# A change to a kernel

A Trainium2 kernel in raw Bass. Each change is traced through the code before it is run; then its result is given, and at the end why.

## The inputs

From the reference program:

~~~python
D_MODEL = 1024
BATCH = 1
SEQ = 1024
DEPTH = 1
DEC_BATCH = 1
DEC_SEQ = 32
PAST_LEN = 128
CHUNK = 64
Q_BLOCK = 128
T_BLOCK = 256
N_MEM = 256
EPS = 1e-6
NEG_INF = -1e30
MLA_HEADS = 8
MLA_Q_LORA = 384
MLA_KV_LORA = 256
MLA_NOPE = 64
MLA_ROPE = 32
MLA_V = 64
ROPE_THETA = 10000.0
MLA_SCALE = (MLA_NOPE + MLA_ROPE) ** -0.5
DIFF_HEADS = 8
DIFF_DH = 32
DIFF_V = 2 * DIFF_DH
DIFF_SCALE = DIFF_DH ** -0.5
MEM_HEADS = 4
MEM_DH = 128
MEM_SCALE = MEM_DH ** -0.5
PEER_HEADS = 8
PEER_NKEYS = 128
PEER_EXPERTS = PEER_NKEYS * PEER_NKEYS
PEER_DKEY = 256
PEER_HALF = PEER_DKEY // 2
PEER_TOPK = 16
BR_A = MLA_HEADS * MLA_V
BR_B = DIFF_HEADS * DIFF_V
BR_M = MEM_HEADS * MEM_DH
IN_SIZES = (MLA_Q_LORA, MLA_KV_LORA, MLA_ROPE, DIFF_HEADS * 2 * DIFF_DH, DIFF_HEADS * 2 * DIFF_DH, BR_B, BR_M)
IN_WIDTH = MLA_Q_LORA + MLA_KV_LORA + MLA_ROPE + 3 * DIFF_HEADS * 2 * DIFF_DH + BR_M
kernel_name = "streaming_hybrid_mla_diffattn_peer_step"
~~~

The reference program's inputs, by name, type and shape:

~~~text
x_prompt: float32 [1, 1024, 1024]
x_sample: float32 [1, 32, 1024]
cache_mla_ckv: float32 [1, 1, 128, 256]
cache_mla_krope: float32 [1, 1, 128, 32]
cache_diff_k: float32 [1, 1, 128, 8, 64]
cache_diff_v: float32 [1, 1, 128, 8, 64]
cache_mem_k: float32 [1, 1, 256, 4, 128]
cache_mem_v: float32 [1, 1, 256, 4, 128]
mem_prompt: float32 [1, 256, 1024]
norm_mix: float32 [1, 1024]
w_in: float32 [1, 1024, 2720]
mla_q_norm: float32 [1, 384]
w_uq: float32 [1, 384, 768]
mla_kv_norm: float32 [1, 256]
w_uk: float32 [1, 256, 512]
w_uv: float32 [1, 256, 512]
diff_lq1: float32 [1, 32]
diff_lk1: float32 [1, 32]
diff_lq2: float32 [1, 32]
diff_lk2: float32 [1, 32]
diff_subln: float32 [1, 64]
norm_mem: float32 [1, 1024]
w_mem_kv: float32 [1, 1024, 1024]
w_br_a: float32 [1, 512, 1024]
w_br_b: float32 [1, 512, 1024]
w_br_m: float32 [1, 512, 1024]
w_gate: float32 [1, 1024, 3072]
b_gate: float32 [1, 3072]
w_o: float32 [1, 1024, 1024]
norm_ffn: float32 [1, 1024]
peer_wq: float32 [1, 1024, 2048]
peer_subkeys: float32 [1, 8, 2, 128, 128]
peer_u: float32 [1, 16384, 1024]
peer_v: float32 [1, 16384, 1024]
norm_final: float32 [1024]
~~~

## The kernel

This version passes the check below. Parts that the changes do not touch are left out, as marked.

~~~python
from contextlib import ExitStack
import numpy as np
import concourse.bass as bass
from concourse import mybir
F32 = mybir.dt.float32
I32 = mybir.dt.int32
U32 = mybir.dt.uint32
ALU = mybir.AluOpType
ACT = mybir.ActivationFunctionType
AX = mybir.AxisListType.X
P = 128
D = 1024
DC = D // P
SEQ, DEC, PAST = 1024, 32, 128
TOK = SEQ + DEC
TILES = -(-TOK // P)
# ... lines 17 to 22 left out
HEADS = 8
NOPE, ROPE, VD = 64, 32, 64
QK = NOPE + ROPE
Q_LORA, KV_LORA = 384, 256
BR = 512
DDH = 32
MEM_HEADS, MDH = 4, 128
MLA_SCALE = QK ** -0.5
DIFF_SCALE = DDH ** -0.5
# ... lines 32 to 38 stand in the diff
IN_W = Z_CUTS[-1]
def until(eng, sem, value, passed):
    eng.wait_ge(sem, value)
    if not isinstance(value, int):
        eng.sem_inc(passed, 1)
# ... lines 44 to 48 left out
def tools(nc, ctx, tag):
    sems = []
    ctx.callback(clear, nc, sems)
    def sb(name, shape, dt=F32):
        return ctx.enter_context(nc.sbuf_tensor(f"{tag}_{name}", shape, dt))
    def psum(name, shape):
        return ctx.enter_context(nc.psum_tensor(f"{tag}_{name}", shape, F32))
    def sem(name):
# ... lines 57 to 72 stand in the diff
    pool.affine_select(out=ident[:, :], in_=ident[:, :], compare_op=ALU.not_equal, fill=1.0, base=0,
                       pattern=[[-1, P]], channel_multiplier=1).then_inc(made, 1)
def project_inputs(nc, a, s):
    MMS, TURNS = 10, 11
    with ExitStack() as ctx:
        sb, psum, sem = tools(nc, ctx, "A")
# ... lines 79 to 133 left out
        def _(sp):
            for w, name in ((g_mix, "norm_mix"), (g_q, "mla_q_norm"), (g_kv, "mla_kv_norm")):
                sp.dma_start(w[:, :], a[name].to_broadcast(list(w.shape))).then_inc(gains, 16)
            w_view = a["w_in"].rearrange("(c p) n -> p c n", p=P)
            for i, (lo, hi) in enumerate(Z_COLS):
                sp.dma_start(w_in[:, :, lo:hi], w_view[:, :, lo:hi]).then_inc(w_z[i], 16)
# ... lines 140 to 169 left out
            sp.wait_ge(v_out, 16 * TILES)
            sp.wait_ge(kv_out, 32 * TILES)
            for i in range(2):
                sp.wait_ge(h_out[i], 16 * ((TILES + 1 - i) // 2))
                sp.wait_ge(d_out[i], 32 * ((TILES + 1 - i) // 2))
            for q in t_out.values():
                sp.wait_ge(q, 16 * TILES)
        @block.tensor
        def _(pe):
            def turn(n, bank, blocks, top):
# ... lines 180 to 183 left out
                last.then_inc(turned, 1)
            def product(n, bank, lhs, w, lo, hi):
# ... lines 186 to 190 left out
                last.then_inc(mm_done, 1)
# ... lines 192 to 371 left out
def cached_and_memory_keys(nc, a, s):
    with ExitStack() as ctx:
# ... lines 374 to 429 left out
        def _(pe):
            count = {"turn": 0, "mm": 0}
            def turn(blocks, top=P):
# ... lines 433 to 437 left out
                last.then_inc(turned, 1)
                count["turn"] += 1
            def product(lhs, w, lo):
# ... lines 441 to 446 left out
                last.then_inc(mm_done, 1)
# ... lines 448 to 522 left out
KEY_TILES = SEQ // P
SAMPLE_KEYS = PAST + DEC
LAM_INIT = 0.8 - 0.6
PAIRS = HEADS // 2
ALIBI_STEP = 2.0 ** (-8.0 * 2 / HEADS)
class Span:
    def __init__(self, tiles, groups):
        self.tiles = tiles
        self.lo = tiles[0] * P
        self.hi = min(TOK, (tiles[-1] + 1) * P)
        self.n = self.hi - self.lo
        self.groups = groups
        self.width = self.n // groups
# ... lines 536 to 543 stand in the diff
        for u in range(heads):
            for t in span.tiles:
                keys = MEM if kind == "mem" else (t + 1) * P if t < KEY_TILES else SAMPLE_KEYS
                jobs.append((kind, u, t, keys, slot, group))
# ... lines 548 to 554 stand in the diff
    JOBS = len(jobs)
    NT = len(span.tiles)
# ... lines 557 to 559 left out
    LAST = {k: max(i for i, j in enumerate(jobs) if j[0] == k) for k in ("mla", "diff", "mem")}
    WIDTH = {"mla": VD, "diff": VD, "mem": MDH}
    def done(g, per, n):
        return g * per + (per + n + 1)
    with ExitStack() as ctx:
        sb, psum, sem = tools(nc, ctx, tag)
# ... lines 566 to 594 left out
        steps, dist = shifted_s[0][:, :].bitcast(I32), probs[0]
        K_IN = 48 if span.sample else 16
# ... lines 597 to 602 left out
        mixed, turned, t_copied = sem("mixed"), sem("turned"), sem("t_copied")
# ... lines 604 to 619 stand in the diff
            for i, name in enumerate(("diff_lq1", "diff_lk1", "diff_lq2", "diff_lk2")):
                sp.dma_start(lam_in[:, i, :], a[name].to_broadcast([P, DDH])).then_inc(small_in, 16)
            sp.dma_start(subln[:, :], a["diff_subln"].to_broadcast([P, VD])).then_inc(small_in, 16)
            def tiles(src):
                return src.rearrange("(t p) n -> p t n", p=P)
            def load_keys(buf, top_row, src, c, signal):
                view = src.rearrange("c p n -> p c n")[:, bass.ds(c, 1), :]
                parts = [(0, 0, span.keys)] + [(SEQ, CACHE, PAST), (SEQ + PAST, SEQ, DEC)] * span.sample
                for lo, src_lo, n in parts:
                    sp.dma_start(buf[0:top_row, lo:lo + n].unsqueeze(1), view[:, :, src_lo:src_lo + n]).then_inc(signal, 16)
            def load_values(buf, rows, cache, g, signal):
                cols = bass.ds(g * P, P)
                sp.dma_start(buf[:, 0:span.keys // P, :], tiles(rows[0:span.keys, :])[:, :, cols]).then_inc(signal, 16)
                if span.sample:
# ... lines 634 to 640 stand in the diff
                    view = s["qT"].rearrange("c p n -> p c n")[:, bass.ds(g * 2 + u, 1), q_cols]
                    sp.dma_start(q_mla[u][0:QK, :].unsqueeze(1), view).then_inc(in_mla[u], 16)
                    load_keys(k_mla[u], QK, s["kT"], g * 2 + u, in_mla[u])
                until(sp, pv_done, done(g, JOBS, LAST["mla"] - JOBS), passed)
                load_values(v_mla, s["vm"], s["vm"][CACHE:CACHE + PAST, :], g, in_vmla)
                until(sp, pv_done, done(g, JOBS, LAST["diff"] - JOBS), passed)
                sp.dma_start(q_diff[:, :].unsqueeze(1), s["dqT"].rearrange("c p n -> p c n")[:, bass.ds(g, 1), q_cols]).then_inc(in_diff, 16)
                load_keys(k_diff, P, s["dkT"], g, in_diff)
                load_values(v_diff, s["dv"], a["cache_diff_v"], g, in_diff)
                until(sp, pv_done, done(g, JOBS, LAST["mem"] - JOBS), passed)
                sp.dma_start(q_mem[:, :].unsqueeze(1), s["mqT"].rearrange("c p n -> p c n")[:, bass.ds(g, 1), q_cols]).then_inc(in_mem, 16)
                for m, v in enumerate((s["mv"], a["cache_mem_v"])[0:MEMS]):
                    sp.dma_start(k_mem[:, m, :].unsqueeze(1), s["mkT"][m].rearrange("h p n -> p h n")[:, bass.ds(g, 1), :]).then_inc(in_mem, 16)
                    sp.dma_start(v_mem[:, m, :, :], tiles(v)[:, :, bass.ds(g * P, P)]).then_inc(in_mem, 16)
            loop(sp, loads)
        @block.gpsimd
        def _(pool):
# ... lines 658 to 666 stand in the diff
                if k < 2:
                    until(pe, exped, done(g, SLOTS, -1), passed)
                elif 2 * NT <= k - 2 < 6 * NT:
# ... lines 670 to 672 left out
            def scores(g, i):
                kind, u, t, keys, slot, _ = jobs[i]
                if t == span.tiles[0]:
                    per, signal = {"mla": (16 + K_IN, in_mla[u]), "diff": (16 + K_IN + K_IN, in_diff),
# ... lines 677 to 679 left out
                lo = 0 if t < KEY_TILES else SEQ
                for m in range(2 if kind == "diff" else 1):
                    free_slot(g, slot + m)
                    out = ps_s[(slot + m) % 2]
                    for c in range(0, keys, 512):
# ... lines 685 to 687 left out
                        elif kind == "diff":
                            part = slice(DDH * (2 * u + m), DDH * (2 * u + m + 1))
# ... lines 690 to 692 left out
                        last = pe.matmul(out[:, c:c + n], lhs, rhs, start=True, stop=True)
                    last.then_inc(scored, 1)
            def bank_free(g, n):
                until(pe, t_copied, done(g, TURNS, n - BANKS if n >= BANKS else -1), passed)
            def turn(g, i):
# ... lines 698 to 702 left out
                for n, c in enumerate(range(0, keys, BLOCKS * P)):
# ... lines 704 to 707 left out
                    last.then_inc(turned, 1)
            def weigh(g, i):
# ... lines 710 to 715 left out
                for b in range(blocks):
# ... lines 717 to 722 left out
                    last = pe.matmul(ps_o[i % BANKS][:, 0:WIDTH[kind]], pT[i % 2][0:w, b * P:(b + 1) * P], v,
                                     start=(b == 0), stop=(b == blocks - 1))
                last.then_inc(pv_done, 1)
            def turn_o(g):
                for n, kind in enumerate(("mla", "diff", "mem")):
# ... lines 728 to 731 left out
                    for c in range(O_GROUPS):
                        group = GROUPS + O_GROUPS * n + c
                        bank_free(g, group)
                        for b in range(BLOCKS * c, min(BLOCKS * c + BLOCKS, NT)):
                            last = pe.transpose(ps_t[group % BANKS][:, (b - BLOCKS * c) * P:(b - BLOCKS * c + 1) * P], o[kind][:, b, :], ident[:, :])
                        last.then_inc(turned, 1)
            pe.wait_ge(made, 2)
            pe.sem_inc(scored, SLOTS)
# ... lines 740 to 754 stand in the diff
                turn_o(g)
            loop(pe, pair)
        @block.scalar
        def _(act):
# ... lines 759 to 766 left out
            def copy(g, i):
                _, _, _, keys, _, group = jobs[i]
                until(act, pv_done, done(g, JOBS, i - 2 if i >= 2 else -1), passed)
                for n, c in enumerate(range(0, keys, BLOCKS * P)):
# ... lines 771 to 773 left out
                    if full:
                        last = act.activation(pT[i % 2][:, c:c + full], bank[:, 0:full], ACT.Copy)
                    if (keys - c) % P and keys - c < BLOCKS * P:
                        w = (keys - c) % P
                        last = act.activation(pT[i % 2][0:w, c + full:c + full + P], bank[0:w, full:full + P], ACT.Copy)
                    last.then_inc(t_copied, 1)
            act.wait_ge(iota_done, 1)
            act.activation(dist[:, :], steps, ACT.Abs).then_inc(dist_done, 1)
            act.wait_ge(lam_summed, 1)
            act.activation(lam_exp[:, :], lam_sum[:, :], ACT.Exp).then_inc(lam_exped, 1)
            act.sem_inc(exped, SLOTS)
            act.sem_inc(t_copied, TURNS)
# ... lines 786 to 803 stand in the diff
                        group = GROUPS + O_GROUPS * n + c
                        until(act, turned, done(g, TURNS, group), passed)
                        k = min(BLOCKS, NT - BLOCKS * c)
                        act.activation(oT[kind][:, BLOCKS * c:BLOCKS * c + k, :].rearrange("p t n -> p (t n)"),
                                       ps_t[group % BANKS][:, 0:k * P], ACT.Copy).then_inc(t_copied, 1)
                    until(act, t_copied, done(g, TURNS, group), passed)
                    view = s["oT"].rearrange("c p n -> p c n")[:, bass.ds(g + PAIRS * n, 1), span.lo:span.lo + NT * P]
                    act.dma_start(view, oT[kind][:, :, :].rearrange("p t n -> p (t n)").unsqueeze(1)).then_inc(oT_out, 16)
            loop(act, pair)
            act.wait_ge(oT_out, 48 * (PAIRS + 1))
        @block.vector
        def _(dve):
            def maximum(g, i):
# ... lines 817 to 819 left out
                if kind == "diff":
                    for m in range(2):
                        if m:
                            until(dve, scored, done(g, SLOTS, slot + 1), passed)
                        lo = D - P - t * P if t < KEY_TILES else D - P - PAST
# ... lines 825 to 862 left out
            def norm_o(g):
                until(dve, o_roots, g + 2, passed)
                dve.reciprocal(o_rs[:, :], o_root[:, :])
                dve.drain()
                n = 2 * NT
                dve.tensor_tensor(o_sq[:, :, :], heads_view, o_rs[:, :].unsqueeze(2).to_broadcast([P, n, VD]), ALU.mult)
                dve.drain()
                dve.tensor_tensor(heads_view, o_sq[:, :, :], g_o[:, :].unsqueeze(1).to_broadcast([P, n, VD]), ALU.mult).then_inc(o_normed, 1)
# ... lines 871 to 884 left out
            dve.sem_inc(shifted, 2 * MIXES)
            dve.sem_inc(maxed, JOBS)
            dve.sem_inc(mixed, MIXES)
            dve.sem_inc(o_taken, JOBS)
# ... lines 889 to 903 stand in the diff
                        square_o()
                        for u in range(2):
# ... lines 906 to 918 stand in the diff
    n_iter = DC // 2
    def done(g, n):
        return g * UNITS + (UNITS + n + 1)
    with ExitStack() as ctx:
        sb, psum, sem = tools(nc, ctx, tag)
        hT, oT = sb("hT", [P, DC, span.n]), sb("oT", [P, BRANCHES * 4, span.n])
# ... lines 925 to 928 left out
        part, acc = sb("part", [P, GROUP]), sb("acc", [P, GROUP])
# ... lines 930 to 935 left out
        block = ctx.enter_context(nc.Block())
        def loop(eng, body):
            if ex:
                for g in range(n_iter):
                    body(g)
            else:
# ... lines 942 to 949 stand in the diff
                e = bass.ds(g * (2 * P) + par * P, P)
                for b in range(BRANCHES):
                    w = a["w_gate"][:, b * D:(b + 1) * D].rearrange("(c p) n -> p c n", p=P)
                    sp.dma_start(w_gate[par][:, b, :, :], w[:, :, e]).then_inc(w_ready[par], 16)
                for b, name in enumerate(("w_br_a", "w_br_b", "w_br_m")):
                    w = a[name].rearrange("(c p) n -> p c n", p=P)
                    sp.dma_start(w_br[par][:, b, :, :], w[:, :, e]).then_inc(w_ready[par], 16)
            def loads(g):
                for par in range(2):
                    until(sp, projected, done(g, (par + 1) * HALF - 1 - UNITS), passed)
                    load_weights(g, par)
            loop(sp, loads)
        @block.gpsimd
# ... lines 963 to 969 stand in the diff
            pe.wait_ge(h_in, 16)
            pe.wait_ge(o_in, 16)
            def blocks(g):
                for n in range(UNITS):
# ... lines 974 to 981 left out
                    for c in range(4):
                        last = pe.matmul(ps_b[n % 2][:, 0:GROUP], w_br[par][:, b, c, :], oT[:, 4 * b + c, tok], start=(c == 0), stop=(c == 3))
                    last.then_inc(projected, 1)
# ... lines 985 to 987 left out
        def _(act):
            act.dma_start(hT[:, :, :], s["hT"].rearrange("c p n -> p c n")[:, :, span.lo:span.hi]).then_inc(h_in, 16)
            act.dma_start(oT[:, :, :], s["oT"].rearrange("c p n -> p c n")[:, :, span.lo:span.hi]).then_inc(o_in, 16)
            act.wait_ge(b_in, 16)
            act.sem_inc(opened, UNITS)
# ... lines 993 to 1003 left out
        def _(dve):
            dve.sem_inc(gated, UNITS)
# ... lines 1006 to 1018 left out
def project_out(nc, a, s, mergedT, h2T, span, tag, ex=None, tile=None, heads=None):
    rows, NT = span.rows, len(span.tiles)
    with ExitStack() as ctx:
        sb, psum, sem = tools(nc, ctx, tag)
# ... lines 1023 to 1027 left out
        h2 = [sb(f"h2{i}", [P, D]) for i in range(2)]
        ms, root, rs = sb("ms", [P, 2]), sb("root", [P, 2]), sb("rs", [P, 2])
        ps_o = [psum(f"out{i}", [P, D]) for i in range(2)]
        ps_t = [psum(f"turn{i}", [P, 512]) for i in range(2)]
        made, w_in, g_in = sem("identity"), sem("w_in"), sem("g_in")
        x_in = [sem(f"x_in{i}") for i in range(2)]
# ... lines 1034 to 1040 stand in the diff
            make_identity(pool, ident, made)
            if ex:
                ex.pool_tile(pool, tile, heads)
        @block.sync
        def _(sp):
# ... lines 1046 to 1048 left out
            sp.dma_start(g_ffn[:, :], a["norm_ffn"].to_broadcast([P, D])).then_inc(g_in, 16)
# ... lines 1050 to 1054 left out
            for t in range(NT):
                if t >= 2:
                    sp.wait_ge(added, t - 1)
                sp.dma_start(xt[t % 2][0:rows[t], :], a["x_all"][span.lo + t * P:span.lo + t * P + rows[t], :]).then_inc(x_in[t % 2], 16)
# ... lines 1059 to 1064 left out
        def _(pe):
            def project(t):
# ... lines 1067 to 1069 left out
                for i in range(2):
                    for c in range(DC):
                        last = pe.matmul(ps_o[t % 2][0:r, 512 * i:512 * i + 512], mergedT[:, c, t * P:t * P + r],
                                         w_o[:, c, 512 * i:512 * i + 512], start=(c == 0), stop=(c == DC - 1))
                last.then_inc(projected, 1)
# ... lines 1075 to 1077 left out
            for t in range(NT):
# ... lines 1079 to 1082 left out
                for i in range(2):
                    if t or i >= 2:
                        pe.wait_ge(t_copied, 2 * t + i - 1)
                    for b in range(4):
# ... lines 1087 to 1093 stand in the diff
                act.wait_ge(squares, t + 1)
                act.activation(root[0:rows[t], t % 2:t % 2 + 1], ms[0:rows[t], t % 2:t % 2 + 1], ACT.Sqrt).then_inc(roots, 1)
            for t in range(NT):
                take_root(t)
                r = rows[t]
                for i in range(2):
# ... lines 1100 to 1106 stand in the diff
            for t in range(NT):
                r, p = rows[t], t % 2
# ... lines 1109 to 1115 left out
                dve.tensor_tensor_reduce(out=h2[p][0:r, :], in0=x1[p][0:r, :], in1=x1[p][0:r, :], scale=1.0 / D, scalar=EPS,
                                         op0=ALU.mult, op1=ALU.add, accum_out=ms[0:r, p:p + 1]).then_inc(squares, 1)
                dve.drain()
                dve.wait_ge(roots, t + 1)
                dve.reciprocal(rs[0:r, p:p + 1], root[0:r, p:p + 1])
# ... lines 1121 to 1127 stand in the diff
    SETS = 2 * HALF
    SCORES = 2 * NT
    n_iter = HEADS // 2
    def done(g, per, n):
        return g * per + (per + n + 1)
    with ExitStack() as ctx:
        sb, psum, sem = tools(nc, ctx, tag)
# ... lines 1135 to 1149 left out
        def loop(eng, body):
            if ex:
                for g in range(n_iter):
                    body(g)
            else:
# ... lines 1155 to 1162 stand in the diff
                w = a["peer_wq"].rearrange("(c p) n -> p c n", p=P)
# ... lines 1164 to 1175 left out
        def _(pe):
            pe.sem_inc(scored, SCORES)
            def head_pair(g):
                for par in range(2):
                    until(pe, w_ready[par], g * 32 + 32, passed)
                    for i in range(HALF):
                        n, j, t = par * HALF + i, i // span.groups, i % span.groups
                        until(pe, q_copied, done(g, SETS, n - 2), passed)
                        for c in range(DC):
                            last = pe.matmul(ps_q[n % 2][:, 0:GROUP], w_q[par][:, c, j * P:(j + 1) * P],
                                             h2T[:, c, t * GROUP:(t + 1) * GROUP], start=(c == 0), stop=(c == DC - 1))
                        last.then_inc(queried, 1)
                        experts_beside("pe", pe, g, n)
                    until(pe, q_copied, done(g, SETS, par * HALF + HALF - 1), passed)
                    for t in range(NT):
                        n = par * NT + t
                        until(pe, s_copied, done(g, SCORES, n - 2), passed)
                        for j in range(2):
                            last = pe.matmul(ps_s[n % 2][0:rows[t], j * P:(j + 1) * P], qT[par][:, j, t * P:t * P + rows[t]],
                                             skT[par][:, j, :], start=True, stop=True)
                        last.then_inc(scored, 1)
            loop(pe, head_pair)
        @block.scalar
        def _(act):
            act.sem_inc(q_copied, SETS)
            for i in range(2):
                act.sem_inc(sc_out[i], 16 * (1 + span.sample))
# ... lines 1203 to 1218 left out
            for i in range(2):
                act.wait_ge(sc_out[i], 16 * (1 + span.sample) * (n_iter + 1))
        @block.vector
        def _(dve):
            dve.sem_inc(s_copied, SCORES)
            def head_pair(g):
                for par in range(2):
                    for i in range(HALF):
                        experts_beside("dve", dve, g, par * HALF + i)
                    per = 16 * (1 + span.sample)
# ... lines 1229 to 1235 left out
PACK = P // DEC
PROMPT_GROUPS = KEY_TILES * HEADS
# ... lines 1238 to 1246 stand in the diff
class Experts:
    def __init__(self, nc, ctx, a, s):
        self.nc, self.a, self.s = nc, a, s
        sb, psum, sem = tools(nc, ctx, "G")
# ... lines 1251 to 1262 left out
        self.part, self.partf = sb("part", [P, 2, TOPK], U32), sb("partf", [P, 2, TOPK])
# ... lines 1264 to 1286 left out
        self.diag_made, self.weighed, self.added = sem("diag_made"), sem("weighed"), sem("added")
        self.y_taken, self.squares, self.roots = sem("y_taken"), sem("squares"), sem("roots")
# ... lines 1289 to 1302 stand in the diff
        return n * len(ON_PE) + (len(ON_PE) + ON_PE.index(c) + 1)
# ... lines 1304 to 1310 stand in the diff
        pool.dma_start(self.g_fin[:, :], self.a["norm_final"].to_broadcast([P, D])).then_inc(self.g_in, 16)
        self.pool_run(pool, 0)
# ... lines 1313 to 1328 left out
    def pool_run(self, pool, t):
        n = t * HEADS
        for i in range(2):
            self.load_scores(pool, n + i, i % 2)
        if t:
            pool.wait_ge(self.h2_copied, t)
        self.load_h2(pool, t)
        pool.wait_ge(self.ranked, n + 1)
        for c in range(TOPK):
            if n or c >= SLOTS_G:
                pool.wait_ge(self.dotted, n * TOPK + c - SLOTS_G + 1)
            self.gather(pool, self.u_rows[c % SLOTS_G], self.a["peer_u"], 0, c, self.u_in[c % SLOTS_G])
        self.load_scores(pool, n + 2, 0)
    def pool_tile(self, pool, t, heads):
        sample = isinstance(t, int) and t == SAMPLE
        for h in heads:
            n = t * HEADS + h
            follow = self.follows(t, h)
            if self.ranks_group(t, h):
                self.load_scores(pool, n + RANK_AHEAD, (h + 1) % 2)
            if follow:
                until(pool, self.ranked, n + 2, self.passed)
            for c in range(TOPK):
                k = c % SLOTS_G
                count, signal = (self.added_at, self.added) if c in ON_DVE else (self.weighed_at, self.weighed)
                last_use = count(n, c - SLOTS_G) if c >= SLOTS_G else count(n - 1, c + SLOTS_G)
                until(pool, signal, last_use, self.passed)
                self.gather(pool, self.v_rows[k], self.a["peer_v"], h % HEADS, c, self.v_in[k])
                if follow:
                    until(pool, self.dotted, n * TOPK + (TOPK + c - SLOTS_G + 1), self.passed)
                    self.gather(pool, self.u_rows[k], self.a["peer_u"], (h + 1) % HEADS, c, self.u_in[k])
                if c == SLOTS_G and h == (0 if sample else 2):
                    until(pool, self.y_ready, t + 1, self.passed)
                    r = DEC if sample else P
                    before = slice(t * P, (t + 1) * P) if isinstance(t, int) else bass.ds(t * P, P)
                    own = slice(t * P, t * P + r) if isinstance(t, int) else bass.ds(t * P, P)
                    pool.dma_start(self.s["y"][before, :], self.y[:, :]).then_inc(self.y_out, 16)
                    pool.dma_start(self.x1[0:r, :], self.s["x1"][own, :]).then_inc(self.x1_in, 16)
                if c == SLOTS_G and h == 3 and not self.last_of_run(t):
                    until(pool, self.h2_copied, t + 1, self.passed)
                    self.load_h2(pool, t + 1)
    def rank(self, dve, m, par, slot, piece):
# ... lines 1371 to 1401 left out
        else:
# ... lines 1403 to 1412 left out
            for j in range(2):
                half = hot[:, j * TOPK:(j + 1) * TOPK, :]
# ... lines 1415 to 1432 left out
    def copy_h2(self, dve, t):
        until(dve, self.h2_in, 16 * (t + 1) if not (isinstance(t, int) and t == SAMPLE) else 16 * (SAMPLE + PACK), self.passed)
# ... lines 1435 to 1441 stand in the diff
        dve.tensor_copy(fold[:, :], ident[:, 0:DEC])
        for q in range(1, PACK):
            dve.drain()
            dve.tensor_tensor(fold[:, :], fold[:, :], ident[:, DEC * q:DEC * (q + 1)], ALU.add)
        dve.memset(self.y[:, :], 0.0)
        dve.drain()
        dve.sem_inc(self.fold_made, 1)
        dve.sem_inc(self.y_ready, 1)
        dve.sem_inc(self.added, len(ON_DVE))
        dve.sem_inc(self.y_taken, 1)
        dve.wait_ge(self.g_in, 16)
        self.dve_run(dve, 0)
    def dve_run(self, dve, t):
        n = t * HEADS
        for m in range(2):
            for piece in range(4):
                self.rank(dve, n + m, m, m, piece)
            self.gate(dve, n + m, m)
        self.copy_h2(dve, t)
        for c in range(TOPK):
            self.dot(dve, n, 0, c)
        self.weigh(dve, n, 0, 0)
        for piece in range(4):
            self.rank(dve, n + 2, 0, 2, piece)
        self.gate(dve, n + 2, 2)
# ... lines 1467 to 1495 left out
    def dve_finish(self, dve, t):
# ... lines 1497 to 1499 left out
        if sample:
            dve.wait_ge(self.weighed, (GROUPS_ALL + 1) * len(ON_PE) + 1)
# ... lines 1502 to 1520 left out
        act.activation(self.egate[:, :], self.best[:, :], ACT.Exp, bias=self.nbest[:, 0:1], accum_out=self.esum[:, 0:1]).then_inc(self.gate_exped, 1)
# ... lines 1522 to 1528 stand in the diff
    def act_run(self, act, t):
        n = t * HEADS
        self.gate_exp(act, n)
        self.gate_exp(act, n + 1)
        self.gelu(act, n, 0)
        self.gate_exp(act, n + 2)
    def act_diag(self, act, t, h, c):
# ... lines 1536 to 1547 left out
    def act_rest(self, act, t, h, c):
# ... lines 1549 to 1553 left out
    def act_finish(self, act, t):
# ... lines 1555 to 1562 stand in the diff
        n, k, i = t * HEADS + h, c % SLOTS_G, ON_PE.index(c)
        sample = isinstance(t, int) and t == SAMPLE
# ... lines 1565 to 1569 left out
        for half in range(2):
            cols = slice(512 * half, 512 * (half + 1))
            last = pe.matmul(self.ps_y[0:r, cols], self.diag[i % DIAGS][:, 0:r], self.v_rows[k][:, cols],
                             start=(h == 0 and i == 0), stop=(not sample and h == HEADS - 1 and c == ON_PE[-1]))
        last.then_inc(self.weighed, 1)
    def pe_finish(self, pe, t):
        if isinstance(t, int) and t == SAMPLE:
            pe.wait_ge(self.added, self.added_at(GROUPS_ALL - 1, ON_DVE[-1]))
            for half in range(2):
# ... lines 1579 to 1605 stand in the diff
                with pool.Fori(0, loops) as i:
                    self.pool_tile(pool, i + first, range(HEADS))
                self.pool_tile(pool, KEY_TILES - 1, range(HEADS))
                self.pool_tile(pool, SAMPLE, range(HEADS // PACK))
                pool.wait_ge(self.y_ready, SAMPLE + 2)
                pool.dma_start(self.s["y"][P + SEQ:P + TOK, :], self.y[0:DEC, :]).then_inc(self.y_out, 16)
                pool.wait_ge(self.y_out, 16 * (SAMPLE + 2))
            @block.vector
            def _(dve):
                self.dve_run(dve, first)
                tiles("dve", dve)
            @block.scalar
            def _(act):
                self.act_run(act, first)
                tiles("act", act)
            @block.tensor
            def _(pe):
                tiles("pe", pe)
def build(nc, a, outs):
    s = dict(outs)
    for name, shape in (("hT", (DC, P, ROWS)), ("vm", (KEYS, BR)), ("kT", (HEADS, QK, KEYS)), ("qT", (HEADS, QK, ROWS)),
                        ("dkT", (4, P, KEYS)), ("dqT", (4, P, ROWS)), ("mqT", (MEM_HEADS, P, ROWS)),
                        ("mkT", (2, MEM_HEADS, P, MEM)), ("oT", (3 * BR // P, P, ROWS)), ("skT", (2 * HEADS, P, P)),
                        ("x1", (ROWS, D)), ("h2", (ROWS, D)), ("h2T", (DC, P, ROWS)), ("sc", (66, P, 2 * P))):
# ... lines 1630 to 1652 stand in the diff
            "cache_mla_ckv", "cache_mla_krope", "cache_diff_k", "cache_diff_v", "cache_mem_k", "cache_mem_v",
            "mem_prompt"]
def rotary_table():
    half = ROPE // 2
# ... lines 1657 to 1700 left out
~~~

## The check

Each version is built for the chip and then run in the instruction-level simulator with its race detector on. The run must end, and the outputs must be finite and agree with the reference within bounds. A version can fail by a data race, a semaphore race, a deadlock, NaN or inf, wrong values, a read of memory that it has not written, or a refusal by the build. The simulator fills memory that was never written with NaN and refuses most reads of bytes that still belong to an earlier tile.

## Change 1, to the kernel above

~~~diff
--- before.py
+++ after.py
@@ -32,7 +32,6 @@
 MEM_SCALE = MDH ** -0.5
 CHUNK = 64
 TOPK = 16
-ATOMS = HEADS * TOPK
 Z_CUTS = [0, Q_LORA, Q_LORA + KV_LORA + ROPE]
 Z_CUTS += [Z_CUTS[-1] + BR * (i + 1) for i in range(4)]
 Z_COLS = list(zip(Z_CUTS[:-1], Z_CUTS[1:]))
@@ -57,16 +56,16 @@
         sems.append(nc.alloc_semaphore(name=f"{tag}_{name}"))
         return sems[-1]
     return sb, psum, sem
-def beside(ex, kind, eng, tile, steps, i, of, half=None):
+def beside(ex, kind, eng, tile, heads, i, of, half=None):
     if ex:
-        groups = len(steps) // TOPK
+        groups = len(heads)
         q = next(q for q in range(groups) if i < of * (q + 1) // groups)
         first, last = of * q // groups, of * (q + 1) // groups
         share = range(TOPK * (i - first) // (last - first), TOPK * (i - first + 1) // (last - first))
         if half is not None:
             share = (share[:len(share) // 2], share[len(share) // 2:])[half]
         for c in share:
-            ex.atom(kind, eng, tile, steps.start + q * TOPK + c)
+            ex.atom(kind, eng, tile, heads[q], c)
 def make_identity(pool, ident, made):
     pool.memset(ident[:, :], 0.0).then_inc(made, 1)
     pool.wait_ge(made, 1)
@@ -536,8 +535,7 @@
         self.sample = self.hi == TOK
         self.keys = SEQ if self.sample else self.hi
         self.rows = [min(P, TOK - t * P) for t in tiles]
-FIRST = Span(list(range(KEY_TILES // 2)), 1)
-SECOND = Span(list(range(KEY_TILES // 2, TILES)), 2)
+SPANS = [Span(list(range(lo, hi)), 1) for lo, hi in ((0, 2), (2, 5), (5, TILES))]
 def attention_jobs(span, blocks):
     jobs, slot, group = [], 0, 0
     for kind, heads in (("mla", 2), ("diff", 2), ("mem", 1)):
@@ -548,7 +546,7 @@
                 slot += 2 if kind == "diff" else 1
                 group += -(-keys // (blocks * P))
     return jobs, slot, group
-def attention(nc, a, s, span, tag, ex=None):
+def attention(nc, a, s, span, tag, ex=None, tiles=None):
     BLOCKS = 4
     BANKS = 1 if ex else 2
     jobs, SLOTS, GROUPS = attention_jobs(span, BLOCKS)
@@ -604,16 +602,20 @@
         pv_done, o_taken = sem("pv_done"), sem("o_taken")
         o_squares, o_roots, o_normed, oT_out = sem("o_squares"), sem("o_roots"), sem("o_normed"), sem("oT_out")
         def loop(eng, body):
-            if ex:
+            if not ex:
+                with eng.Fori(0, PAIRS) as g:
+                    body(g, None, None)
+            elif len(tiles) == 1:
+                per = HEADS // PAIRS
+                for g in range(PAIRS):
+                    body(g, tiles[0], range(g * per, (g + 1) * per))
+            else:
+                per = HEADS // 2
                 with eng.Fori(0, PAIRS // 2) as t:
                     for half in range(2):
-                        body(t * 2 + half, t, half)
-            else:
-                with eng.Fori(0, PAIRS) as g:
-                    body(g, None, None)
-        def experts_beside(kind, eng, t, half, i, share=None):
-            if ex:
-                beside(ex, kind, eng, t, range(half * (ATOMS // 2), (half + 1) * (ATOMS // 2)), i, JOBS, share)
+                        body(t * 2 + half, t + tiles[0], range(half * per, (half + 1) * per))
+        def experts_beside(kind, eng, tile, heads, i, share=None):
+            beside(ex, kind, eng, tile, heads, i, JOBS, share)
         block = ctx.enter_context(nc.Block())
         @block.sync
         def _(sp):
@@ -634,7 +636,7 @@
                     sp.dma_start(buf[:, KEY_TILES, :], cache[:, cols]).then_inc(signal, 16)
                     sp.dma_start(buf[0:DEC, KEY_TILES + 1, :], rows[SEQ:TOK, cols]).then_inc(signal, 16)
             q_cols = slice(span.lo, span.lo + NT * P)
-            def loads(g, t, half):
+            def loads(g, tile, heads):
                 for u in range(2):
                     last = max(j[4] for j in jobs if j[0] == "mla" and j[1] == u)
                     until(sp, scored, done(g, SLOTS, last - SLOTS), passed)
@@ -658,9 +660,12 @@
             make_identity(pool, ident, made)
             pool.iota(steps, pattern=[[1, D]], base=P - D, channel_multiplier=-1).then_inc(iota_done, 1)
             if ex:
-                ex.pool_start(pool)
-                with pool.Fori(0, PAIRS // 2) as t:
-                    ex.pool_tile(pool, t, range(HEADS))
+                ex.pool_start(pool, tiles[0])
+                if len(tiles) == 1:
+                    ex.pool_tile(pool, tiles[0], range(HEADS))
+                else:
+                    with pool.Fori(0, len(tiles)) as t:
+                        ex.pool_tile(pool, t + tiles[0], range(HEADS))
         @block.tensor
         def _(pe):
             def free_slot(g, k):
@@ -740,15 +745,15 @@
             pe.sem_inc(turned, TURNS)
             pe.sem_inc(pv_done, JOBS)
             if ex:
-                ex.pe_start(pe)
-            def pair(g, tile, half):
+                ex.pe_start(pe, tiles[0])
+            def pair(g, tile, heads):
                 scores(g, 0)
                 for i in range(JOBS):
                     if i + 1 < JOBS:
                         scores(g, i + 1)
-                    experts_beside("pe", pe, tile, half, i, 0)
+                    experts_beside("pe", pe, tile, heads, i, 0)
                     turn(g, i)
-                    experts_beside("pe", pe, tile, half, i, 1)
+                    experts_beside("pe", pe, tile, heads, i, 1)
                     if i >= 1:
                         weigh(g, i - 1)
                 weigh(g, JOBS - 1)
@@ -786,18 +791,18 @@
             act.sem_inc(o_roots, 1)
             act.sem_inc(oT_out, 48)
             if ex:
-                ex.act_start(act)
-            def pair(g, tile, half):
+                ex.act_start(act, tiles[0])
+            def pair(g, tile, heads):
                 exp(g, 0)
                 for i in range(JOBS):
-                    experts_beside("act_diag", act, tile, half, i)
+                    experts_beside("act_diag", act, tile, heads, i)
                     copy(g, i)
                     if i + 1 < JOBS:
                         exp(g, i + 1)
                     if i == LAST["diff"] + 2:
                         until(act, o_squares, g + 2, passed)
                         act.activation(o_root[:, :], o_ms[:, :], ACT.Sqrt).then_inc(o_roots, 1)
-                    experts_beside("act_rest", act, tile, half, i)
+                    experts_beside("act_rest", act, tile, heads, i)
                 until(act, oT_out, g * 48 + 48, passed)
                 for n, kind in enumerate(("mla", "diff", "mem")):
                     for c in range(O_GROUPS):
@@ -889,15 +894,15 @@
             dve.sem_inc(o_squares, 1)
             dve.sem_inc(o_normed, 1)
             if ex:
-                ex.dve_start(dve)
-            def pair(g, tile, half):
+                ex.dve_start(dve, tiles[0])
+            def pair(g, tile, heads):
                 maximum(g, 0)
                 for i in range(JOBS):
                     if jobs[i][0] == "diff":
                         mix(g, i)
                     if i >= 2:
                         take_o(g, i - 2)
-                    experts_beside("dve", dve, tile, half, i, 0)
+                    experts_beside("dve", dve, tile, heads, i, 0)
                     if i + 1 < JOBS:
                         maximum(g, i + 1)
                     if i == LAST["diff"] + 2:
@@ -906,13 +911,15 @@
                             dve.tensor_scalar(bias[u][:, :], bias[u][:, :], ALIBI_STEP, None, ALU.mult)
                     if i == LAST["diff"] + 3:
                         norm_o(g)
-                    experts_beside("dve", dve, tile, half, i, 1)
+                    experts_beside("dve", dve, tile, heads, i, 1)
                 take_o(g, JOBS - 2)
                 take_o(g, JOBS - 1)
+                if LAST["diff"] + 3 >= JOBS:
+                    norm_o(g)
             loop(dve, pair)
 BRANCHES = 3
 QUERY = 2 * P
-def merge_branches(nc, a, s, mergedT, span, tag, ex=None, tile=None):
+def merge_branches(nc, a, s, mergedT, span, tag, ex=None, tile=None, heads=None):
     GROUP = span.width
     HALF = BRANCHES * span.groups
     UNITS = 2 * HALF
@@ -942,8 +949,7 @@
                 with eng.Fori(0, n_iter) as g:
                     body(g)
         def experts_beside(kind, eng, g, n):
-            if ex:
-                beside(ex, kind, eng, tile, range(ATOMS), g * UNITS + n, n_iter * UNITS)
+            beside(ex, kind, eng, tile, heads, g * UNITS + n, n_iter * UNITS)
         @block.sync
         def _(sp):
             def load_weights(g, par):
@@ -963,7 +969,7 @@
         def _(pool):
             pool.dma_start(b_gate[:, :, :], a["b_gate"].rearrange("p (b e) -> p b e", e=DC)).then_inc(b_in, 16)
             if ex:
-                ex.pool_tile(pool, tile, range(HEADS))
+                ex.pool_tile(pool, tile, heads)
         @block.tensor
         def _(pe):
             pe.sem_inc(projected, UNITS)
@@ -1034,7 +1040,6 @@
         projected, added, squares, roots, normed = (sem(n) for n in ("projected", "added", "squares", "roots", "normed"))
         turned, t_copied = sem("turned"), sem("t_copied")
         rows_out = [sem(f"rows_out{i}") for i in range(2)]
-        steps = range(heads.start * TOPK, heads.stop * TOPK) if ex else None
         block = ctx.enter_context(nc.Block())
         @block.gpsimd
         def _(pool):
@@ -1087,7 +1092,7 @@
                         c = 4 * i + b
                         last = pe.transpose(ps_t[i][:, b * P:b * P + r], h2[t % 2][0:r, c * P:(c + 1) * P], ident[0:r, 0:r])
                     last.then_inc(turned, 1)
-                beside(ex, "pe", pe, tile, steps, t, NT)
+                beside(ex, "pe", pe, tile, heads, t, NT)
         @block.scalar
         def _(act):
             def take_root(t):
@@ -1100,7 +1105,7 @@
                     act.wait_ge(turned, 2 * t + i + 1)
                     act.activation(h2T[:, 4 * i:4 * i + 4, t * P:t * P + r],
                                    ps_t[i][:, :].rearrange("p (c n) -> p c n", n=P)[:, :, 0:r], ACT.Copy).then_inc(t_copied, 1)
-                beside(ex, "act", act, tile, steps, t, NT)
+                beside(ex, "act", act, tile, heads, t, NT)
         @block.vector
         def _(dve):
             dve.wait_ge(g_in, 16)
@@ -1121,7 +1126,7 @@
                 dve.drain()
                 dve.scalar_tensor_tensor(out=h2[p][0:r, :], in0=x1[p][0:r, :], scalar=rs[0:r, p:p + 1], in1=g_ffn[0:r, :],
                                          op0=ALU.mult, op1=ALU.mult).then_inc(normed, 1)
-                beside(ex, "dve", dve, tile, steps, t, NT)
+                beside(ex, "dve", dve, tile, heads, t, NT)
 def score_experts(nc, a, s, h2T, span, tag, ex=None, tile=None, heads=None):
     rows, NT, GROUP = span.rows, len(span.tiles), span.width
     HALF = 2 * span.groups
@@ -1155,8 +1160,7 @@
                 with eng.Fori(0, n_iter) as g:
                     body(g)
         def experts_beside(kind, eng, g, n):
-            if ex:
-                beside(ex, kind, eng, tile, range(heads.start * TOPK, heads.stop * TOPK), g * SETS + n, n_iter * SETS)
+            beside(ex, kind, eng, tile, heads, g * SETS + n, n_iter * SETS)
         @block.sync
         def _(sp):
             def load_weights(g, par):
@@ -1238,9 +1242,9 @@
 GROUPS_ALL = PROMPT_GROUPS + HEADS // PACK
 RANK_AHEAD = 3
 SAMPLE = KEY_TILES
-RUNS = {0: len(FIRST.tiles), len(FIRST.tiles): TILES}
+RUN_ENDS = [span.tiles[-1] + 1 for span in SPANS]
 LOWEST = -3.0e38
-DVE_SLOTS = (1, 4, 6)
+DVE_SLOTS = (3, 7)
 ON_DVE = [c for c in range(TOPK) if c % SLOTS_G in DVE_SLOTS]
 ON_PE = [c for c in range(TOPK) if c % SLOTS_G not in DVE_SLOTS]
 DIAGS = next(n for n in (4, 5, 6) if len(ON_PE) % n == 0)
@@ -1289,14 +1293,14 @@
         self.y_ready, self.y_out = sem("y_ready"), sem("y_out")
     @staticmethod
     def last_of_run(t):
-        return isinstance(t, int) and t + 1 in RUNS.values()
+        return isinstance(t, int) and t + 1 in RUN_ENDS
     def follows(self, t, h):
         heads = HEADS // PACK if isinstance(t, int) and t == SAMPLE else HEADS
         return not (self.last_of_run(t) and h == heads - 1)
     def ranks_group(self, t, h):
         if not isinstance(t, int) or t == SAMPLE:
             return not isinstance(t, int)
-        end = GROUPS_ALL if t >= len(FIRST.tiles) else len(FIRST.tiles) * HEADS
+        end = min(next(end for end in RUN_ENDS if t < end) * HEADS, GROUPS_ALL)
         return t * HEADS + h + RANK_AHEAD < end
     @staticmethod
     def weighed_at(n, c):
@@ -1304,7 +1308,9 @@
     @staticmethod
     def added_at(n, c):
         return n * len(ON_DVE) + (len(ON_DVE) + ON_DVE.index(c) + 1)
-    def pool_start(self, pool):
+    def pool_start(self, pool, t):
+        if t:
+            return self.pool_run(pool, t)
         make_identity(pool, self.ident, self.made)
         pool.iota(self.ranks[:, :], pattern=[[1, TOPK]], base=0, channel_multiplier=0,
                   allow_small_or_imprecise_dtypes=True).then_inc(self.ranks_made, 1)
@@ -1435,7 +1441,9 @@
         dve.drain()
         dve.tensor_copy(self.h2[:, :], self.h2_next[:, :]).then_inc(self.h2_copied, 1)
         dve.drain()
-    def dve_start(self, dve):
+    def dve_start(self, dve, t):
+        if t:
+            return self.dve_run(dve, t)
         dve.wait_ge(self.made, 2)
         dve.wait_ge(self.ranks_made, 1)
         fold, ident = self.fold, self.ident
@@ -1522,7 +1530,9 @@
     def gelu(self, act, m, par):
         until(act, self.group_dotted, m + 1, self.passed)
         act.activation(self.gelus[par][:, :], self.dots[par][:, :], ACT.Gelu).then_inc(self.gelu_done, 1)
-    def act_start(self, act):
+    def act_start(self, act, t):
+        if t:
+            return self.act_run(act, t)
         act.wait_ge(self.made, 2)
         act.sem_inc(self.diag_made, 2 * len(ON_PE))
         self.act_run(act, 0)
@@ -1555,8 +1565,9 @@
         r = DEC if isinstance(t, int) and t == SAMPLE else P
         until(act, self.squares, t + 1, self.passed)
         act.activation(self.root[0:r, :], self.ms[0:r, :], ACT.Sqrt).then_inc(self.roots, 1)
-    def pe_start(self, pe):
-        pe.sem_inc(self.weighed, len(ON_PE))
+    def pe_start(self, pe, t):
+        if t == 0:
+            pe.sem_inc(self.weighed, len(ON_PE))
     def pe_step(self, pe, t, h, c):
         if c not in ON_PE:
             return
@@ -1579,27 +1590,29 @@
                 cols = slice(512 * half, 512 * (half + 1))
                 last = pe.matmul(self.ps_y[0:DEC, cols], self.fold[:, :], self.acc[:, cols], start=False, stop=True)
             last.then_inc(self.weighed, 1)
-    def atom(self, kind, eng, t, k):
+    def atom(self, kind, eng, t, h, c):
         parts = {"pe": (self.pe_step, self.pe_finish), "dve": (self.dve_step, self.dve_finish),
                  "act": (self.act_diag, self.act_rest, self.act_finish),
                  "act_diag": (self.act_diag,), "act_rest": (self.act_rest, self.act_finish)}[kind]
-        last = k == (TOPK * HEADS // PACK if isinstance(t, int) and t == SAMPLE else ATOMS) - 1
+        groups = HEADS // PACK if isinstance(t, int) and t == SAMPLE else HEADS
+        last = h == groups - 1 and c == TOPK - 1
         for part in parts:
             if part not in (self.pe_finish, self.dve_finish, self.act_finish):
-                part(eng, t, k // TOPK, k % TOPK)
+                part(eng, t, h, c)
             elif last:
                 part(eng, t)
-    def second_run(self):
-        first, loops = len(FIRST.tiles), KEY_TILES - 1 - len(FIRST.tiles)
+    def last_run(self):
+        first, loops = SPANS[-1].tiles[0], KEY_TILES - 1 - SPANS[-1].tiles[0]
         with self.nc.Block() as block:
+            def steps(kind, eng, t, heads):
+                for h in range(heads):
+                    for c in range(TOPK):
+                        self.atom(kind, eng, t, h, c)
             def tiles(kind, eng):
                 with eng.Fori(0, loops) as i:
-                    for k in range(ATOMS):
-                        self.atom(kind, eng, i + first, k)
-                for k in range(ATOMS):
-                    self.atom(kind, eng, KEY_TILES - 1, k)
-                for k in range(TOPK * HEADS // PACK):
-                    self.atom(kind, eng, SAMPLE, k)
+                    steps(kind, eng, i + first, HEADS)
+                steps(kind, eng, KEY_TILES - 1, HEADS)
+                steps(kind, eng, SAMPLE, HEADS // PACK)
             @block.gpsimd
             def _(pool):
                 self.pool_run(pool, first)
@@ -1630,23 +1643,25 @@
         s[name] = nc.dram_tensor(f"scratch_{name}", shape, F32, kind="Internal").ap()
     project_inputs(nc, a, s)
     cached_and_memory_keys(nc, a, s)
-    attention(nc, a, s, FIRST, "C1")
+    attention(nc, a, s, SPANS[0], "C0")
     with ExitStack() as ctx:
-        mergedT = ctx.enter_context(nc.sbuf_tensor("mergedT1", [P, DC, FIRST.n], F32))
-        merge_branches(nc, a, s, mergedT, FIRST, "D1")
-        h2T = ctx.enter_context(nc.sbuf_tensor("h2T1", [P, DC, FIRST.n], F32))
-        project_out(nc, a, s, mergedT, h2T, FIRST, "E1")
-        score_experts(nc, a, s, h2T, FIRST, "F1")
+        mergedT = ctx.enter_context(nc.sbuf_tensor("mergedT0", [P, DC, SPANS[0].n], F32))
+        merge_branches(nc, a, s, mergedT, SPANS[0], "D0")
+        h2T = ctx.enter_context(nc.sbuf_tensor("h2T0", [P, DC, SPANS[0].n], F32))
+        project_out(nc, a, s, mergedT, h2T, SPANS[0], "E0")
+        score_experts(nc, a, s, h2T, SPANS[0], "F0")
     with ExitStack() as experts_ctx:
         ex = Experts(nc, experts_ctx, a, s)
-        attention(nc, a, s, SECOND, "C2", ex)
-        with ExitStack() as ctx:
-            mergedT = ctx.enter_context(nc.sbuf_tensor("mergedT2", [P, DC, SECOND.n], F32))
-            merge_branches(nc, a, s, mergedT, SECOND, "D2", ex, 2)
-            h2T = ctx.enter_context(nc.sbuf_tensor("h2T2", [P, DC, SECOND.n], F32))
-            project_out(nc, a, s, mergedT, h2T, SECOND, "E2", ex, 3, range(0, 3))
-            score_experts(nc, a, s, h2T, SECOND, "F2", ex, 3, range(3, HEADS))
-        ex.second_run()
+        for i, span in enumerate(SPANS[1:], 1):
+            *first, last = SPANS[i - 1].tiles
+            attention(nc, a, s, span, f"C{i}", ex, first)
+            with ExitStack() as ctx:
+                mergedT = ctx.enter_context(nc.sbuf_tensor(f"mergedT{i}", [P, DC, span.n], F32))
+                merge_branches(nc, a, s, mergedT, span, f"D{i}", ex, last, range(0, 5))
+                h2T = ctx.enter_context(nc.sbuf_tensor(f"h2T{i}", [P, DC, span.n], F32))
+                project_out(nc, a, s, mergedT, h2T, span, f"E{i}", ex, last, range(5, 6))
+                score_experts(nc, a, s, h2T, span, f"F{i}", ex, last, range(6, HEADS))
+        ex.last_run()
 _WEIGHTS = ["norm_mix", "w_in", "mla_q_norm", "w_uq", "mla_kv_norm", "w_uk", "w_uv", "diff_lq1", "diff_lk1",
             "diff_lq2", "diff_lk2", "diff_subln", "norm_mem", "w_mem_kv", "w_br_a", "w_br_b", "w_br_m", "w_gate",
             "b_gate", "w_o", "norm_ffn", "peer_wq", "peer_subkeys", "peer_u", "peer_v", "norm_final",
~~~

### Trace

1. The diff, hunk by hunk.
 - ATOMS is removed. `beside` takes `heads` and calls `ex.atom(kind, eng, tile, heads[q], c)`.
 - FIRST/SECOND become SPANS: tiles 0-1, 2-4, 5-8, each with one group.
 - `attention` takes `tiles`, with a Python loop for one tile and Fori for two. DVE gains `norm_o` after the loop.
 - merge, project_out and score_experts take `heads`, which sets expert head shares.
 - RUNS becomes RUN_ENDS. DVE_SLOTS goes from (1,4,6) to (3,7), touching ON_DVE, ON_PE, DIAGS and the counts of `added`, `weighed`, `diag_made`.
 - The `*_start` methods take t. `last_run` replaces `second_run`. `build` loops over the spans.

2. Spans. Tiles 0-1: lo 0, hi 256, n 256. Tiles 2-4: 256 to 640, n 384. Tiles 5-8: 640 to min(1056,1152)=1056, n 416, `sample` true. Width is 256, 384 and 416. `ps_b[n % 2][:, 0:GROUP]` with 416 fp32 is 1664 bytes, below the 2 KiB bank the Trainium skill gives for one matmul. Old widths were 512 and 272, so 416 is inside a range already allocated. `q_cols` ends at 640+4*128=1152, the old SECOND end (512+5*128). Closed.

3. Space. Beside the experts, the old span had n=544 and NT=5; now n is at most 416 and NT at most 4. hT and mergedT each shrink by 8*128*4=4096 bytes, oT by 12*128*4=6144. `part` and `acc` grow by 144*4=576 bytes each. The net falls, and no sum is needed.

4. Which SLOTS_G fits? Its line is left out. `count(n - 1, c + SLOTS_G)` for every c below SLOTS_G needs c+SLOTS_G to be a last use within 16, which gives 8. Then the old ON_DVE = 1,4,6,9,12,14 leaves 10 on PE with DIAGS 5, consistent. New ON_DVE = 3,7,11,15; ON_PE has 12 members; 12 % 4 = 0, so DIAGS = 4. `next` finds a value.

5. Slot waits with the new classes. For c=15, `count(n, 7)` is `added_at` = 4n+4+1+1 = 4n+6. Before group n the total is 4+4n, and c=3 and c=7 add two: 4n+6. For c=7, `count(n-1, 15)` = 4(n-1)+8 = 4n+4, all of group n-1. On PE, `weighed_at(n-1, 14)` = 12(n-1)+12+11+1 = 12n+12, again everything before group n. `pe_finish` waits for 65*4+8 = 268; the pre-increment 4 plus 66*4 is 268. Met exactly.

6. PSUM accumulation. `start=(h == 0 and i == 0)` hits c=0, and `stop` hits c=14, now `ON_PE[-1]`. In the sample tile no step stops; `pe_finish` continues with `start=False, stop=True`. Each half still starts once per tile. The last atom is c=15, where PE returns early and `pe_finish` follows, so the fold comes after c=14. For DVE, c=15 is its own add and `dve_finish` comes after it.

7. Which tiles run where? i=1: `*first, last = [0,1]` gives [0] and 1. C1 runs tile 0 in four pairs with heads 0-1, 2-3, 4-5, 6-7: all 8. D1, E1 and F1 run tile 1 with heads 0-4, 5, 6-7. i=2: [2,3] and 4. C2's Fori has PAIRS//2 = 2 trips, tiles 2 and 3, pairs t*2+half = 0..3, heads 0-3 and 4-7. `last_run` has first 5, loops 7-5=2: tiles 5, 6, then 7, then 8. None is missed or doubled, and pool's heads match in every phase.

8. Shares in `beside`. C1: JOBS 15, two heads, cut at 7: 16 atoms over 7 jobs (2 or 3 each), then over 8 (2 each). C2: JOBS 20, four heads, 5 jobs each, cuts 0,3,6,9,12,16. D: of = 4*6=24 over five heads, cuts 4,9,14,19,24. E1: 16 over 3 = 5,5,6; E2: 4 each. F: of = 16, 8 units per head, 2 atoms each. The ranges tile 0..15 without a gap.

9. Run boundaries. RUN_ENDS = [2,5,9]. Tile 1 at h=7: `follows` is false. `ranks_group(1, h)`: end = min(16,66), so h up to 4. C2 has symbolic tiles up to 3; group 3*8+7+3 = 34 is below 40, and `load_h2(t + 1)` reads tile 4, whose h2 E1 wrote. Tile 7: end = min(72,66) = 66, h up to 6, as before. F0 supplies groups 0-15, F1 16-39, F2 40-65, each before its reader's block.

10. Restart at t=2. `pool_run` waits `h2_copied` >= 2: tiles 0 and 1 copied gives 2. `ranked` >= 17: 16 groups ranked, and `dve_run` supplies the next. For c=0, `dotted` >= 256-8+1 = 249, already 256; for c=8, 257, met by the first dot. So the first eight gathers let DVE start. `dve_start(2)` and `act_start(2)` go straight to the runs, and `pe_start` adds only at t=0, so no pre-increment is repeated. ACT's order gate_exp n, n+1, gelu n, gate_exp n+2 follows DVE's order in `dve_run`. Tile 0's pre-increments are still made, those of `added`, `weighed` and `diag_made` by the new lengths of ON_DVE and ON_PE.

11. Does norm_o run once per pair? LAST["diff"] = 4NT-1. NT=2: JOBS 10, +2 = 9 inside the loop, +3 = 10 outside; the added `if` fires. NT=3: 14 < 15. NT=4: 18 < 20. At i=9, `take_o(7)` precedes `square_o`, and ACT's Sqrt at i=9 raises `o_roots` without needing anything later from DVE. The late `norm_o` then waits for that. PE's `turn_o` comes after its job loop, and PE's last `weigh` does not need `norm_o`, so `take_o(9)` finishes. Its `heads_view` still becomes normalised before o_normed rises. No cycle.

12. Pair wraparound. SLOTS = 7NT = 14, 21, 28. With 21, slot 0 of the next pair reuses the bank of slot 20; `if k < 2: until(pe, exped, done(g, SLOTS, -1), passed)` waits for all of the previous pair. JOBS 15 has the same odd wrap; `copy` waits `-1` for i<2, which is all old `pv_done`. O_GROUPS is now 1 for each span (NT at most 4). These hold for either parity. In C1 g is an int, so `until` omits `passed`, as with merge's unrolled loop.

13. Could finer or coarser shares deadlock? DVE's half 0 comes before `maximum(g, i + 1)`, while `act_rest` comes after `exp(g, i+1)`. So an expert step in half 0 must not wait for ACT's rest part of that same job. Old half-0 members were c = 0,2,4,5,6,8,9,10,11,13. New ones include 3 (C2), 12 (C2) and 14 (C1's eight-job heads). c=15 always falls in half 1 because `share[len(share) // 2:]` holds the last. The dve_step lines that place the gate are left out, so c = 3, 12 and 14 cannot be excluded; a residual risk only.

14. Diags. A C2 share holds at most three PE entries (0,1,2 or 12,13,14) with DIAGS 4. The fourth-last diag then belongs to an earlier share, which PE can finish before ACT's current `copy`. The slot distance of 8 exceeds the largest C share of 4, so pool's gather for c needs c-8, at least one share back. E's shares of 5 or 6 replace about 10. Closed.

15. Weighing. The counts, spans and restarts agree. The riskiest access is the restart at t=2 beside attention, closed by `pool.wait_ge(self.ranked, n + 1)` with `dve_start` before `pair` and by 249 <= 256. What remains is the placement of the hidden gate step against the new half shares (a possible hang). A pass is the forecast.

Verdict before the run: it passes the check (chance of passing: 78 in 100).

### Result

The version passed the check.

## Why change 1 passed

A near version deadlocked:

~~~text
DeadlockException: Deadlock detected!
simulate(): machine quiescent with 5 timeline(s) still parked — deadlock:
  The program has branches, so an instruction said to be still to come may never run.
  Core 0: PE is stuck at I-2223 (EventSemaphore, just before kernel.py:741): C0_o_normed (Sem123) is 1 and must be >= 2. Everything found on this core that adds to it has run; DVE I-2458 (EventSemaphore) is the last in program order.
[cut]
~~~

From that version to this one:

~~~diff
--- before.py
+++ after.py
@@ -915,4 +915,6 @@
                 take_o(g, JOBS - 2)
                 take_o(g, JOBS - 1)
+                if LAST["diff"] + 3 >= JOBS:
+                    norm_o(g)
             loop(dve, pair)
 BRANCHES = 3
~~~

`attention` places `norm_o` by job index, and the new spans change how many jobs follow the last diff job. Per pair there are 2·NT mla, 2·NT diff and NT mem jobs, so JOBS is 5·NT and `LAST["diff"]` is 4·NT − 1. For the first span NT is 2: JOBS is 10 and LAST is 7. `if i == LAST["diff"] + 2:` fires at i = 9, but `if i == LAST["diff"] + 3:` asks for i = 10, past the loop. Spans of 3 and 4 tiles reach it at 14 of 15 and 18 of 20.

The added `if LAST["diff"] + 3 >= JOBS:` with `norm_o(g)` after `take_o(g, JOBS - 1)` supplies the missing call exactly there. ACT's square root at i = 9 has been issued without needing it, so no cycle arises.

The near version lacks those two lines. Its C0 pair emits no `norm_o`, so the only addition to `o_normed` is `dve.sem_inc(o_normed, 1)`. The message shows `C0_o_normed` at 1 where PE needs 2, with every increment found already run. The wait likely stands in the left-out part of `turn_o`. The old spans, with NT 4 and 5, reached the index inside the loop (18 of 20, 22 of 25), which protected them. The code and the message decide this.

On a chip. No chip run of this version is shown, and a pass in the simulator leaves that open.

The trace in hindsight. The forecast was right. Step 11 decided it: 9 inside, 10 outside, the added `if` fires. One number is false: step 14's "E's shares of 5 or 6 replace about 10". The old phase ran three heads over five tiles, giving shares of 16, 8, 8, 8 and 8; of the new ones E1 has 5, 5, 6 and E2 has 4 each. The conclusion is unharmed. Step 4 inferred SLOTS_G as 8, step 12 took O_GROUPS as 1, and steps 13 and 14 rested on left-out expert steps. The pass settles step 13's doubt about c = 3, 12 and 14 as far as the simulator goes. Step 15 named the restart at t = 2 as riskiest; the near run shows the tail of the two-tile span was the fragile place.

To carry over. When a change shortens a span whose loop issues deferred work at a fixed offset past a job index, compute that index against the loop's trip count for every span, and check that the work a later wait counts on is still emitted once.
